# A change to a kernel

A Trainium2 kernel in raw Bass. Each change is traced through the code before it is run; then its result is given, and at the end why.

## The inputs

From the reference program:

~~~python
D_MODEL = 1024
BATCH = 1
SEQ = 1024
DEPTH = 1
PLE_DIM = 256
D_MIX = D_MODEL
GDN_HEADS = 4
GDN_DK = 128
GDN_DV = 128
GDN_QK_W = GDN_HEADS * GDN_DK
GDN_V_W = GDN_HEADS * GDN_DV
GDN_CONV = 4
GDN_CHUNK = 64
CONF_CH = D_MIX - GDN_V_W
CONF_WIDTH = 31
N_GROUPS = 8
EXPERTS_PER_GROUP = 8
N_EXPERTS = N_GROUPS * EXPERTS_PER_GROUP
TOP_K = 2
D_EXPERT = 256
MOE_BLOCK = 128
EPS = 1e-6
IN_COLS = 2 * GDN_QK_W + 2 * GDN_V_W + 2 * GDN_HEADS + 2 * CONF_CH
kernel_name = 'hybrid_gdn_conformer_hmoe_block'
_drawn_inputs = setup_inputs
def setup_inputs(seed: int = 0) -> dict:
    key = jax.random.key(seed)
    ks = jax.random.split(key, 24)
    f32 = jnp.float32
    def nrm(k, shape, scale):
        return jax.random.normal(k, shape, f32) * scale
    def gain(k, shape):
        return 1.0 + 0.05 * jax.random.normal(k, shape, f32)
    dt = jnp.exp(jax.random.uniform(ks[5], (DEPTH, GDN_HEADS), f32, np.log(1e-3), np.log(1e-1)))
    return {
        'x': nrm(ks[0], (BATCH, SEQ, D_MODEL), 1.0),
        'p': nrm(ks[1], (DEPTH, BATCH, SEQ, PLE_DIM), 1.0),
        'g_mix': gain(ks[2], (DEPTH, D_MODEL)),
        'w_in': nrm(ks[3], (DEPTH, D_MODEL, IN_COLS), D_MODEL ** -0.5),
        'w_conv_qkv': nrm(ks[4], (DEPTH, GDN_CONV, 2 * GDN_QK_W + GDN_V_W), GDN_CONV ** -0.5),
        'a_log': jnp.log(jax.random.uniform(ks[6], (DEPTH, GDN_HEADS), f32, 1.0, 16.0)),
        'dt_bias': dt + jnp.log(-jnp.expm1(-dt)),
        'g_gdn_out': gain(ks[7], (DEPTH, GDN_DV)),
        'b_glu': nrm(ks[8], (DEPTH, 2 * CONF_CH), 0.02),
        'w_conv_dw': nrm(ks[9], (DEPTH, CONF_WIDTH, CONF_CH), CONF_WIDTH ** -0.5),
        'b_conv_dw': nrm(ks[10], (DEPTH, CONF_CH), 0.02),
        'ln_conv_g': gain(ks[11], (DEPTH, CONF_CH)),
        'ln_conv_b': nrm(ks[12], (DEPTH, CONF_CH), 0.02),
        'w_out': nrm(ks[13], (DEPTH, D_MIX, D_MODEL), D_MIX ** -0.5),
        'g_moe': gain(ks[14], (DEPTH, D_MODEL)),
        'w_group_router': nrm(ks[15], (DEPTH, D_MODEL, N_GROUPS), D_MODEL ** -0.5),
        'w_expert_router': nrm(ks[16], (DEPTH, D_MODEL, N_EXPERTS), D_MODEL ** -0.5),
        'w_up': nrm(ks[17], (DEPTH, N_EXPERTS, D_MODEL, 2 * D_EXPERT), D_MODEL ** -0.5),
        'w_down': nrm(ks[18], (DEPTH, N_EXPERTS, D_EXPERT, D_MODEL), D_EXPERT ** -0.5),
        'g_ple': gain(ks[19], (DEPTH, D_MODEL)),
        'w_ple_gate': nrm(ks[20], (DEPTH, D_MODEL, D_MODEL), D_MODEL ** -0.5),
        'w_ple_proj': nrm(ks[21], (DEPTH, PLE_DIM, D_MODEL), PLE_DIM ** -0.5),
        'g_final': gain(ks[22], (D_MODEL,)),
    }
def setup_inputs(seed=0):
    import zlib
    import numpy as np
    out = dict(_drawn_inputs(seed))
    spreads = {}
    factors = {'b_glu': 3.714, 'ln_conv_b': 4.496, 'g_ple': 6.908}
    for name, (base, spread) in spreads.items():
        noise = np.random.default_rng([zlib.crc32(name.encode()), seed]).standard_normal(out[name].shape)
        drawn = base * np.exp(spread * noise) if base else spread * noise
        out[name] = __import__('jax').numpy.asarray(drawn.astype(out[name].dtype))
    for name, factor in factors.items():
        out[name] = (out[name] * factor).astype(out[name].dtype)
    return out
~~~

## The kernel

This version passes the check below. Parts that the changes do not touch are left out, as marked.

~~~python
from contextlib import ExitStack
import concourse.bass as bass
from concourse import mybir
P = 128
F32 = mybir.dt.float32
F32R = mybir.dt.float32r
F16 = mybir.dt.float16
BF16 = mybir.dt.bfloat16
I32 = mybir.dt.int32
ALU = mybir.AluOpType
ACT = mybir.ActivationFunctionType
AX = mybir.AxisListType
ds = bass.ds
# ... lines 14 to 18 left out
    def __init__(self, sem, names, credit=False):
        self.sem, self.names, self.next = sem, list(names), 0
# ... lines 21 to 30 left out
def hybrid_block_kernel(nc, x, p, g_mix, w_in, w_conv_qkv, a_log, dt_bias, g_gdn_out, b_glu,
                        w_conv_dw, b_conv_dw, ln_conv_g, ln_conv_b, w_out, g_moe, w_group_router,
                        w_expert_router, w_up, w_down, g_ple, w_ple_gate, w_ple_proj, g_final, out):
    T, D = x.shape[1], x.shape[2]
    NT, NJ = T // P, D // P
    H, DK = a_log.shape[1], g_gdn_out.shape[1]
    QKV = w_conv_qkv.shape[2]
    NQ = QKV // P
# ... lines 39 to 52 left out
    G2 = range(2)
    def sb(name, shape, dt=F32, ctx=None):
        return (ctx or top).enter_context(nc.sbuf_tensor(name, shape, dt))
    def psum(name, shape, dt=F32, ctx=None):
        return (ctx or top).enter_context(nc.psum_tensor(name, shape, dt))
    def sem(name):
        return top.enter_context(nc.semaphore(name))
    s_turn = sem("s_turn")
    def wait_alone(eng, sem_, value):
        eng.wait_ge(sem_, value)
        eng.sem_inc(s_turn, 1)
    def mm3(ps, lhs, rhs, first, last):
        for k, (a, b) in enumerate(((0, 0), (0, 1), (1, 0))):
            ins = nc.tensor.matmul(ps, lhs[a], rhs[b], start=first and k == 0, stop=last and k == 2)
        return ins
    with top:
        ident = sb("ident", [P, P])
# ... lines 70 to 73 left out
        qkvT = sb("qkvT", [P, NQ, T], ctx=proj)
# ... lines 75 to 87 left out
        def at_right(name, shape, dt=F32):
# ... lines 89 to 92 left out
        HF = [slice(0, 512), slice(512, 1024)]
# ... lines 94 to 102 left out
        def for_taps(name, shape, dt=F32):
# ... lines 104 to 125 left out
        kind = [n[0] for n in order]
# ... lines 127 to 150 left out
        with ExitStack() as c1:
# ... lines 152 to 186 left out
            def _(act):
# ... lines 188 to 212 left out
                def drain(b):
                    i, ps = num[b], ps_b[bank(b)]
                    if kind[b] == "u":
                        return
                    for h in G2:
# ... lines 218 to 224 left out
                        elif kind[b] == "z":
                            nc.scalar.activation(zT[:, i, HF[h]], ps[:, h, :], ACT.Copy).then_inc(a_drain, 1)
                        else:
# ... lines 228 to 232 left out
                            nc.scalar.activation(cin[c][:, KQ - 1 + 512 * h:KQ - 1 + 512 * (h + 1)], ps[:, h, :],
                                                 ACT.Copy).then_inc(a_drain, 1)
                def decay_inputs():
                    act.wait_ge(*p_steps.sem_at("ba"))
                    nc.scalar.activation(ba[:], ps_ba[:, :, 2 * H:4 * H], ACT.Copy).then_inc(*a_steps("ba"))
# ... lines 238 to 270 left out
                nc.scalar.activation(wba[:, :, 0:2 * H], wbraw[:], ACT.Copy).then_inc(*a_steps("ba_hi"))
# ... lines 272 to 282 left out
            def _(pool):
                done = 0
                def alone(ins):
# ... lines 286 to 288 left out
                    pool.wait_ge(g_mask, done)
# ... lines 290 to 298 left out
                for t in range(NT):
                    pool.wait_ge(a_sq, t + 1)
                    nc.gpsimd.tensor_scalar(ss[:, t:t + 1], ss[:, t:t + 1], 1.0 / D, EPS, ALU.mult, ALU.add).then_inc(*g_steps(f"ms{t}"))
# ... lines 302 to 320 left out
                for t in range(NT):
                    if t >= 2:
                        pool.wait_ge(*p_steps.sem_at(f"E{t - 2}"))
                    nc.gpsimd.tensor_tensor(GT[t % 2], sm["g"][:, t, :].unsqueeze(2).to_broadcast(F4),
                                            tri[:].unsqueeze(1).to_broadcast(F4), ALU.mult).then_inc(*g_steps(f"GT{t}"))
            @blk.vector
            def _(dve):
# ... lines 328 to 339 left out
                def low(t):
                    dve.wait_ge(a_hi, t + 1)
                    nc.vector.tensor_tensor(n1[1][:, :, t * P:(t + 1) * P], ps_x[t % 2],
                                            n1[0][:, :, t * P:(t + 1) * P].bitcast(F32), ALU.subtract).then_inc(v_lo, 1)
                def w_low(b):
                    dve.wait_ge(a_wh, b + 1)
                    nc.vector.tensor_tensor(wl[wslot(b)], wraw[b % 2][:], wh[wslot(b)].bitcast(F32),
                                            ALU.subtract).then_inc(v_low, 1)
# ... lines 348 to 368 left out
                nc.vector.tensor_tensor(wba[:, :, 2 * H:4 * H], wbraw[:], wba[:, :, 0:2 * H].bitcast(F32), ALU.subtract).then_inc(*v_steps("ba_lo"))
                dve.wait_ge(*a_steps.sem_at("vecs"))
                dve.wait_ge(*v_steps.sem_at("pad"))
                def gated(i, h):
# ... lines 373 to 375 left out
                    nc.vector.scalar_tensor_tensor(upad[:, KC - 1 + 512 * h:KC - 1 + 512 * (h + 1)], ps_b[bank(b)][:, h, :],
                                                   BGLU(i), gate[:, HF[h]], ALU.add, ALU.mult).then_inc(v_u, 1)
# ... lines 378 to 408 left out
                def softplus_inputs():
# ... lines 410 to 413 left out
                    nc.vector.tensor_tensor(sm["y"][:], ba[:, :, H:2 * H], dtb[:].unsqueeze(1).to_broadcast(hb), ALU.add).then_inc(*v_steps("y"))
# ... lines 415 to 426 left out
                    dve.wait_ge(*v_steps.sem_at("sp"))
# ... lines 428 to 513 left out
            def _(pe):
# ... lines 515 to 517 left out
                nc.tensor.transpose(ps_v[:, 1, 0:RV], vrow[0:RV, 1, :], ident[0:RV, 0:RV]).then_inc(*p_steps("vecs"))
# ... lines 519 to 531 left out
                def part(b, h, js):
                    w, ps = wslot(b), ps_b[bank(b)]
# ... lines 534 to 621 left out
        v_one = Steps(sem("dve_one"), ["ms", "rc", "bk"] + both("vb") + ["eq"] + both("c8", "cr") + ["ee"] + both("qk", "lt") + ["ec"] + elim)
# ... lines 623 to 629 left out
        with ExitStack() as c4:
# ... lines 631 to 674 left out
            def _(act):
# ... lines 676 to 684 left out
                def keys(i):
                    for g in G2:
# ... lines 687 to 689 left out
                        nc.scalar.activation(kt[i % 2][g][:], Bk[g][:], ACT.Copy).then_inc(*a_one(f"kt{g}"))
# ... lines 691 to 700 left out
                def blocks(i):
                    for g in G2:
# ... lines 703 to 705 left out
                        nc.scalar.activation(Y[g][:], A[g][0][:], ACT.Copy).then_inc(*a_one(f"y8{g}"))
                def kept(i, l):
                    for g in G2:
# ... lines 709 to 715 left out
                        else:
                            nc.scalar.activation(U[g][CK[1], :, CK[0]], A[g][0][CK[1], :, CK[1]], ACT.Copy).then_inc(*a_two(f"U{l}{g}"))
                def corner(i):
                    for g in G2:
                        act.wait_ge(*p_two.sem_at(f"Y6{g}", i))
                        nc.scalar.activation(Y[g][CK[0], :, CK[1]], A[g][1][CK[0], :, CK[0]], ACT.Copy, scale=-1.0).then_inc(*a_two(f"Y6{g}"))
# ... lines 722 to 733 left out
                def solved(i, g):
# ... lines 735 to 739 left out
                    nc.scalar.activation(va[:], Bk[1][:], ACT.Copy).then_inc(*a_two(f"va{g}"))
# ... lines 741 to 785 left out
            def _(pool):
                def scaled(i):
# ... lines 788 to 790 left out
                    for g in G2:
                        tab = dti[:, rows(i, g), :]
                        nc.gpsimd.tensor_tensor(tab, tab, brk[:, tile_of(i, g), :].unsqueeze(2).to_broadcast(F4), ALU.mult).then_inc(*g_one(f"dt{g}"))
                    for g in G2:
# ... lines 795 to 799 left out
                        nc.gpsimd.tensor_tensor(d8[g][:], dti[:, rows(i, g), :], blk8[:].unsqueeze(1).to_broadcast(F4), ALU.mult).then_inc(*g_one(f"d8{g}"))
                def level(i, l, g, to, done):
                    nc.gpsimd.tensor_tensor(to[:], LT[g][:], lev[:, l - 3:l - 2, :].to_broadcast(F4), ALU.mult).then_inc(*done)
# ... lines 803 to 829 left out
                def decayed(i, g):
# ... lines 831 to 833 left out
                    nc.gpsimd.tensor_tensor(Sg[:], S[g][:], gtc[:, rows(i, g)].unsqueeze(2).to_broadcast(F4), ALU.mult).then_inc(*g_two(f"Sg{g}"))
# ... lines 835 to 884 left out
            def _(dve):
# ... lines 886 to 906 left out
                def corners(i):
                    for g in G2:
                        dve.wait_ge(*p_one.sem_at(f"KK{g}", i))
                        dve.wait_ge(*g_one.sem_at(f"d8{g}", i))
                        nc.vector.tensor_tensor(d8[g][:], Bk[2 + g][:], d8[g][:], ALU.mult).then_inc(*v_one(f"c8{g}"))
                    for g in G2:
                        dve.wait_ge(*v_one.sem_at(f"c8{g}", i))
# ... lines 914 to 932 left out
                def start_blocks(i):
# ... lines 934 to 936 left out
                    nc.vector.tensor_copy(X8[:], dl8[:].unsqueeze(1).to_broadcast([P, 2 * H, BS])).then_inc(*v_one("ec"))
                def eliminate(i, columns):
                    for m in columns:
# ... lines 940 to 944 left out
                        nc.vector.tensor_tensor(X8[:, :, 0:m], X8[:, :, 0:m], tmp8[:, :, 0:m], ALU.subtract).then_inc(*v_one(f"ex{m}"))
# ... lines 946 to 969 left out
                def remainder(i, g):
# ... lines 971 to 975 left out
                    nc.vector.tensor_tensor(R[:], vb[i % 2][g][:], Bk[0][:], ALU.subtract).then_inc(*v_two(f"R{g}"))
# ... lines 977 to 1047 left out
            def _(pe):
# ... lines 1049 to 1059 left out
                def turn(i, c, g):
# ... lines 1061 to 1070 left out
                    heads(lambda h: nc.tensor.transpose(bank[:, h], qkvs[g][:, H * n + h], ident[:])).then_inc(*p_one(f"t{c}{g}"))
# ... lines 1072 to 1083 left out
                def blocks(i):
                    for g in G2:
# ... lines 1086 to 1088 left out
                        heads(lambda h: nc.tensor.transpose(A[g][0][:, h], X[g][:, h], ident[:])).then_inc(*p_one(f"Y8{g}"))
# ... lines 1090 to 1155 left out
                def turn_out(i, g):
# ... lines 1157 to 1161 left out
                    heads(lambda h: nc.tensor.transpose(Bk[g][:, h], on[g][:, h], ident[:])).then_inc(*p_two(f"ty{g}"))
# ... lines 1163 to 1271 left out
        def early(t, n):
            return isinstance(t, int) and t < n
        def tile(t):
            return hres[:, ds(t, 1), :] if not isinstance(t, int) else hres[:, t:t + 1, :]
        o_mh, o_ml, o_o0, o_o1, o_h0, o_h1, o_sq, o_ms, o_rs = (sem("out_" + n) for n in ("mh", "ml", "o0", "o1", "h0", "h1", "sq", "ms", "rs"))
        o_xn, o_T, o_xT, o_r, o_lg = (sem("out_" + n) for n in ("xn", "T", "xT", "r", "lg"))
        s_wo_hi, s_wo_lo = sem("s_wo_hi"), sem("s_wo_lo")
        s_wr, s_wrp, s_gb = sem("s_wr"), sem("s_wrp"), sem("s_gb")
        s_xr = [sem(f"s_xr{g}") for g in G2]
# ... lines 1281 to 1286 stand in the diff
            xr = [sb(f"xr{g}", [P, D], ctx=c5) for g in G2]
            xn2 = [sb(f"xn2{g}", [P, D], ctx=c5) for g in G2]
            xT = sb("xT", [P, NJ, P], ctx=c5)
            gB = sb("gB", [P, D], ctx=c5)
            wr = sb("wr", [P, NJ, NRP], ctx=c5)
            junk5 = sb("junk5", [P, D], BF16, c5)
            s1 = [sb(f"s1{g}", [P, 1], ctx=c5) for g in G2]
            r1 = [sb(f"r1{g}", [P, 1], ctx=c5) for g in G2]
            ps_o = psum("ps_o", [P, 2, 512], ctx=c5)
            ps_T = psum("ps_T", [P, NJ, P], ctx=c5)
            ps_r = psum("ps_r", [P, 512], ctx=c5)
            blk = c5.enter_context(nc.Block())
            @blk.sync
            def _(sp):
                for j in range(NWO, NJ):
                    sp.wait_ge(s_wo_lo, j - NWO + 1)
# ... lines 1303 to 1308 stand in the diff
                    else:
                        wait_alone(sp, o_h1, t + 1)
                        sp.dma_start(xr[g][:], x[0, ds((t + 2) * P, P), :]).then_inc(s_xr[g], 16)
                        wait_alone(sp, o_xn, t + 1)
                    sp.dma_start(xn_rows[ds(t * P, P), :], xn2[g][:]).then_inc(s_xn[g], 16)
# ... lines 1314 to 1317 left out
            def _(act):
# ... lines 1319 to 1322 left out
                def mix_high(t, g):
# ... lines 1324 to 1327 left out
                    nc.scalar.activation(mix[g][0][:, H:NJ, :], convT[:, :, tok], ACT.Copy).then_inc(o_mh, 1)
                def channels(t):
# ... lines 1330 to 1333 left out
                    nc.scalar.activation(xT[:, 4:8, :], ps_T[:, 4:8, :], ACT.Copy).then_inc(o_xT, 1)
                mix_high(0, 0)
                for j in range(NJ):
                    act.wait_ge(s_wo[j % NWO], 16 * (j // NWO + 2))
                    nc.scalar.activation(wo[0][:, j, :], wo_raw[j % NWO], ACT.Copy).then_inc(s_wo_hi, 1)
                def step(t, g, i, last):
# ... lines 1340 to 1345 left out
                    nc.scalar.activation(junk5[:].unsqueeze(1), tile(t), ACT.Square, scale=float(D) ** -0.5, accum_out=s1[g][:]).then_inc(o_sq, 1)
# ... lines 1347 to 1361 left out
            def _(dve):
                def mix_low(t, g):
# ... lines 1364 to 1366 left out
                    nc.vector.tensor_tensor(mix[g][1][:, H:NJ, :], convT[:, :, tok], mix[g][0][:, H:NJ, :].bitcast(F32),
                                            ALU.subtract).then_inc(o_ml, 1)
                def keep_logits(t):
                    dve.wait_ge(o_r, t + 1)
                    nc.vector.tensor_copy(logits[:, ds(t, 1), :], ps_r[:, 0:NR].unsqueeze(1)).then_inc(o_lg, 1)
                mix_low(0, 0)
                for j in range(NJ):
                    dve.wait_ge(s_wo_hi, j + 1)
                    nc.vector.tensor_tensor(wo[1][:, j, :], wo_raw[j % NWO], wo[0][:, j, :].bitcast(F32), ALU.subtract).then_inc(s_wo_lo, 1)
# ... lines 1376 to 1397 left out
            def _(pe):
# ... lines 1399 to 1405 left out
                def out_both():
                    for j in range(NJ):
                        pe.wait_ge(s_wo_lo, j + 1)
# ... lines 1409 to 1413 left out
                def transposes(t, g):
                    pe.wait_ge(o_xn, t + 1)
                    if not early(t, 1):
                        pe.wait_ge(o_xT, t)
                    for j in range(NJ):
                        last = nc.tensor.transpose(ps_T[:, j, :], xn2[g][:, j * P:(j + 1) * P], ident[:])
                    last.then_inc(o_T, 1)
# ... lines 1421 to 1451 left out
        def at_edge(name, shape, dt=F32):
            return edge.enter_context(nc.sbuf_tensor(name, shape, dt, side="right"))
        xg = [at_edge(f"xg{k}", [P, D]) for k in range(NS)]
        xg_x = at_edge("xg_x", [C, D])
# ... lines 1456 to 1458 left out
        def gather(to, count, index):
            nc.gpsimd.indirect_dma_start(to, None, xn_rows, bass.IndirectOffsetOnAxis(index, 0),
                                         bounds_check=T - 1, oob_is_err=False).then_inc(count, 16)
# ... lines 1462 to 1466 left out
        def fetch_up(sp, k, c, e):
            sp.dma_start(wup[k][c][:], up_p[:, e, :, :]).then_inc(s_up[k], 16)
# ... lines 1469 to 1474 stand in the diff
            i64 = sb("i64", [P, NE], ctx=c6)
            iP = sb("iP", [P, P], ctx=c6)
            iN = sb("iN", [P, NIP], ctx=c6)
            val = sb("val", [P, NT, 2], ctx=c6)
            stri = sb("stri", [P, P], BF16, c6)
            on16 = sb("on16", [P, P], BF16, c6)
            t8 = {n: sb("r8_" + n, W8, ctx=c6) for n in ("gd", "ge", "eq", "ca", "oh", "ing", "d", "e1", "c1", "o1", "d2", "e2", "c2")}
            t1 = {n: sb("r1_" + n, [P, NT, 1], ctx=c6) for n in ("gm", "gs", "gw", "gi", "m1", "i1", "m2", "i2", "ex", "dn", "rc")}
            t2 = {n: sb("r2_" + n, [P, NT, 2], ctx=c6) for n in ("ev", "rank", "m", "slot", "ovk", "pk", "a", "b", "c", "up", "ep", "pair", "mp", "mn")}
            big = sb("r_big", [P, NT, NG, 8], ctx=c6)
            oh = sb("r_oh", [P, NT, 2, NE], BF16, c6)
            ohs = sb("r_ohs", [P, NT, NE], BF16, c6)
            rt = sb("r_rt", [P, NT, NE], ctx=c6)
            w4 = sb("r_w4", [P, NT, 2, NE], ctx=c6)
            nxa, nex, cum, ovs, one64 = (sb("r_" + n, [P, NE], ctx=c6) for n in ("nxa", "nex", "cum", "ovs", "one64"))
            itf = sb("r_itf", [P, 2 * NT, NIP], ctx=c6)
            it16 = sb("r_it16", [P, 2 * NT, NIP], F16, c6)
            sl16 = sb("r_sl16", [P, 2 * NT, P], F16, c6)
# ... lines 1493 to 1501 stand in the diff
            def _(sp):
                for k in range(NS):
# ... lines 1504 to 1508 left out
            def _(dve):
                done = 0
                def then(ins, name=None):
                    nonlocal done
                    done += 1
                    ins.then_inc(s_rv, 1)
                    dve.wait_ge(s_rv, done)
# ... lines 1516 to 1601 left out
            def _(pool):
# ... lines 1603 to 1620 left out
                    nc.gpsimd.tensor_copy(gi[k][:], gidx[:, k:k + 1]).then_inc(s_idx, 1)
                for k in range(NS):
                    pool.wait_ge(s_idx, k + 1)
# ... lines 1624 to 1635 stand in the diff
                for t in range(NT):
                    last = nc.tensor.matmul(ps_tot[:, 0:NE], on16[:], ohs[:, t, :], start=t == 0, stop=t == NT - 1)
                last.then_inc(s_rp, 1)
                earlier = ps_pre[:].rearrange("p t e -> p (t e)")
                nc.tensor.matmul(earlier, stri[:], flat, start=True, stop=False)
# ... lines 1641 to 1653 stand in the diff
        N_X, N_0 = 3, 7
        wring.close()
        wgs = ExitStack()
        def pieces(first_, last_):
# ... lines 1658 to 1690 stand in the diff
            xgT_x = sb("xgT_x", [P, NJ, C], ctx=c7)
            sil_x = sb("sil_x", [C, FE], ctx=c7)
            hb_x = sb("hb_x", [C, FE], ctx=c7)
            hT_x = sb("hT_x", [P, NJF, C], ctx=c7)
            ye_x = qkvT[0:C, NT + 1, :]
# ... lines 1696 to 1700 left out
            ye = [qkvT[:, NT + 2 + k, :] for k in range(NS)]
            ps_x = [psum(f"ps_xg{h}", [P, NJ // 2, P], ctx=c7) for h in G2]
            ps_u = [psum(f"ps_u{k}", [P, 2 * FE], ctx=c7) for k in range(NS)]
            ps_h = psum("ps_hx", [P, NJF, 2 * P], ctx=c7)
# ... lines 1705 to 1716 left out
            def _(sp):
                def fetch_over(v):
                    e = sp.value_load(eov[0:1, ds(v, 1)], min_val=0, max_val=NE - 1)
                    wait_alone(sp, s_od, v + 1)
                    sp.dma_start(wup_x[:], up_p[:, ds(e, 1), :, :]).then_inc(s_oup, 16)
                    sp.dma_start(wdn_x[:], dn_p[:, ds(e, 1), :, :]).then_inc(s_odn, 16)
                def fetch_pairs(first_, last_):
                    with sp.Fori(first_, last_) as i:
                        for k in range(NS):
# ... lines 1726 to 1730 left out
                            for c in G2:
                                fetch_down(sp, k, c, ds(p + NS + NPR * c, 1))
# ... lines 1733 to 1741 left out
                for j in range(NWJ):
                    if j >= NRAW:
                        sp.wait_ge(s_wg_lo, j - NRAW + 1)
# ... lines 1745 to 1753 stand in the diff
                        sp.dma_start(gF, g_final.unsqueeze(0).partition_broadcast(P)).then_inc(s_gfin, 16)
                for k in range(NS):
                    sp.wait_ge(s_sto[k], 16 * NIT)
# ... lines 1757 to 1762 stand in the diff
                    nc.gpsimd.tensor_copy(gi[k][:], gidx[:, p]).then_inc(s_idx, 1)
                    wait_alone(pool, s_idx, count)
                    gather(xg[k][:], s_gat[k], gi[k][:, 0:1])
                def scatter(k, p, count):
                    nc.gpsimd.tensor_copy(si[k][:], sidx[:, p]).then_inc(s_idx, 1)
                    wait_alone(pool, s_idx, count)
                    nc.gpsimd.indirect_dma_start(y_rows, bass.IndirectOffsetOnAxis(si[k][:, 0:1], 0), ye[k], None,
                                                 bounds_check=2 * T - 1, oob_is_err=False).then_inc(s_sto[k], 16)
                def turn(i, k):
                    p = NS * i + k
                    wait_alone(pool, s_T, p - NS + 1)
                    fetch_tokens(k, ds(p, 1), 2 * p - NS + 1)
# ... lines 1775 to 1777 left out
                def over_tokens(v):
                    nc.gpsimd.tensor_copy(gi_x[:], gidx[0:C, ds(NPR + v, 1)]).then_inc(s_oidx, 1)
# ... lines 1780 to 1786 left out
                with pool.If(n_over > 0):
                    with pool.Fori(0, n_over) as v:
                        nc.gpsimd.tensor_copy(si_x[:], sidx[0:C, ds(NPR + v, 1)]).then_inc(s_oidx, 1)
# ... lines 1790 to 1792 left out
                        nc.gpsimd.indirect_dma_start(y_rows, bass.IndirectOffsetOnAxis(si_x[:, 0:1], 0), ye_x, None,
                                                     bounds_check=2 * T - 1, oob_is_err=False).then_inc(s_osto, 16)
# ... lines 1795 to 1805 left out
            def _(act):
                def tokens(k, p):
                    act.wait_ge(s_T, p + 1)
                    nc.scalar.activation(xgT[k][:, 0:HJ, :], ps_x[0][:], ACT.Copy).then_inc(s_x0, 1)
                def silu(k, p, rows=slice(0, P)):
                    act.wait_ge(s_u, p + 1)
# ... lines 1812 to 1819 stand in the diff
                    silu(k, p)
                    if not last:
                        tokens(1 - k, p + 1)
                    result(k, p, None if isinstance(i, int) and i == 0 else 16 * i)
                def weights_high(j):
                    act.wait_ge(s_wg[j % NRAW], 16 * (j // NRAW + 1))
                    nc.scalar.activation(wg[0][j], wg_raw[j % NRAW], ACT.Copy).then_inc(s_wg_hi, 1)
# ... lines 1827 to 1833 left out
                with act.If(n_over > 0):
                    with act.Fori(0, n_over) as v:
                        act.wait_ge(s_oT, v + 1)
                        nc.scalar.activation(xgT_x[:, 0:HJ, :], ps_x[0][:, :, 0:C], ACT.Copy).then_inc(s_ox0, 1)
# ... lines 1838 to 1840 left out
                        nc.scalar.activation(ye_x[:, HF[0]], ps_y[HC[0], 0, :], ACT.Copy).then_inc(s_oy0, 1)
# ... lines 1842 to 1857 left out
            def _(dve):
# ... lines 1859 to 1866 left out
                def hidden_turned(k, p):
                    dve.wait_ge(s_hT, p + 1)
                    if not first(p, NS):
                        dve.wait_ge(s_d, p - NS + 1)
# ... lines 1871 to 1878 stand in the diff
                    hidden(k, p)
                    if not last:
# ... lines 1881 to 1883 left out
                def weights_low(j):
                    dve.wait_ge(s_wg_hi, j + 1)
                    nc.vector.tensor_tensor(wg[1][j], wg_raw[j % NRAW], wg[0][j].bitcast(F32), ALU.subtract).then_inc(s_wg_lo, 1)
# ... lines 1887 to 1893 left out
                with dve.If(n_over > 0):
                    with dve.Fori(0, n_over) as v:
# ... lines 1896 to 1902 left out
                        nc.vector.tensor_copy(ye_x[:, HF[1]], ps_y[HC[0], 1, :]).then_inc(s_oy1, 1)
# ... lines 1904 to 1921 left out
            def _(pe):
# ... lines 1923 to 2005 left out
                    for k in range(NS):
                        pair(i, k)
# ... lines 2008 to 2015 stand in the diff
        with ExitStack() as c8:
# ... lines 2017 to 2032 stand in the diff
                    if last_pair(t):
                        sp.wait_ge(f_out, t + 1)
# ... lines 2035 to 2042 stand in the diff
                for g in G2:
                    sp.wait_ge(s_fo[g], 16 * NT // 2)
            @blk.scalar
            def _(act):
                def square(t, g, n):
                    nc.scalar.activation(junk8[n][:].unsqueeze(1), tile(t), ACT.Square, scale=float(D) ** -0.5,
                                         accum_out=s8[n][g][:]).then_inc((f_sqa, f_sqb)[n], 1)
                def square_ahead(t, g):
                    if not early(t, 1):
                        act.wait_ge(f_sqa, t)
                    wait_alone(act, f_y2, t + 1)
                    square(t, g, 0)
                def high(t, g):
# ... lines 2056 to 2066 stand in the diff
                def step(t, g, i, last):
                    act.wait_ge(f_g0, t + 1)
                    nc.scalar.activation(hn[g][:, HF[0]], ps_g[:, 0, :], ACT.Sigmoid).then_inc(f_sg0, 1)
                    if not last:
                        high(t + 1, 1 - g)
                    act.wait_ge(f_g1, t + 1)
                    nc.scalar.activation(hn[g][:, HF[1]], ps_g[:, 1, :], ACT.Sigmoid).then_inc(f_sg1, 1)
                    if not early(t, 1):
                        act.wait_ge(f_sqb, t)
                    wait_alone(act, f_h3, t + 1)
# ... lines 2077 to 2096 left out
            def _(dve):
                def add_experts(t, g, i):
                    def gate(k):
                        return gates[:, ds(t, 1), k:k + 1].squeeze(1)
                    dve.wait_ge(s_fy[g], 16 + 16 * i)
                    nc.vector.scalar_tensor_tensor(tile(t), yy[g].unsqueeze(1), gate(0), tile(t), ALU.mult, ALU.add).then_inc(f_y1, 1)
                    dve.wait_ge(s_fz[g], 16 + 16 * i)
                    dve.wait_ge(f_y1, t + 1)
                    nc.vector.scalar_tensor_tensor(tile(t), yz[g].unsqueeze(1), gate(1), tile(t), ALU.mult, ALU.add).then_inc(f_y2, 1)
                def scale(t, g):
                    dve.wait_ge(f_rsa, t + 1)
# ... lines 2108 to 2118 stand in the diff
                scale(0, 0)
                low(0, 0)
                def step(t, g, i, last):
# ... lines 2122 to 2130 stand in the diff
                    half(1)
                    dve.wait_ge(f_m1, t + 1)
                    nc.vector.tensor_tensor(tile(t), tile(t), hn[g][:].unsqueeze(1), ALU.add).then_inc(f_h3, 1)
# ... lines 2134 to 2136 left out
                    if not early(t, 2):
                        dve.wait_ge(s_fo[g], 16 * i)
                    nc.vector.scalar_tensor_tensor(ho[g].unsqueeze(1), tile(t), r8[1][g][:], gF.unsqueeze(1), ALU.mult, ALU.mult).then_inc(f_out, 1)
# ... lines 2140 to 2181 stand in the diff
        proj.close()
INS = ["x", "p", "g_mix", "w_in", "w_conv_qkv", "a_log", "dt_bias", "g_gdn_out", "b_glu", "w_conv_dw",
       "b_conv_dw", "ln_conv_g", "ln_conv_b", "w_out", "g_moe", "w_group_router", "w_expert_router",
       "w_up", "w_down", "g_ple", "w_ple_gate", "w_ple_proj", "g_final"]
def kernel(**inputs):
# ... lines 2187 to 2196 left out
    shape = tuple(inputs["x"].shape)
# ... lines 2198 to 2201 left out
~~~

## The check

Each version is built for the chip and then run in the instruction-level simulator with its race detector on. The run must end, and the outputs must be finite and agree with the reference within bounds. A version can fail by a data race, a semaphore race, a deadlock, NaN or inf, wrong values, a read of memory that it has not written, or a refusal by the build. The simulator fills memory that was never written with NaN and refuses most reads of bytes that still belong to an earlier tile. The race detector takes semaphore waits and drains, with what follows from them, as order. Queue order serves between TensorE's matmuls and transposes, except in the row-tile case below; on another engine it does not order a compute instruction's write after an earlier compute instruction's read, whatever the distance. It also counts as data races, when nothing orders them, two engines on one PSUM bank and 32-partition quadrant, reads included; two matmuls from different row tiles of one tiling mode into one bank and quadrant; and two Pool instructions in which different Q7 cores both read or both write the same 16 partitions, the cores being counted from each operand's start partition. A wait on an engine's compute instruction covers its earlier compute instructions. Most reads of SBUF or PSUM bytes last written under another tensor's name are refused, padding included.

## Change 1, to the kernel above

~~~diff
--- before.py
+++ after.py
@@ -1281,6 +1281,12 @@
         s_xn = [sem(f"s_xn{g}") for g in G2]
         s_half = sem("s_half")
         NRP = 96
+        PD = p.shape[3]
+        NJP = PD // P
+        pp_rows = nc.dram_tensor("pp_rows", (T, D), F32, kind="Internal").ap()
+        p_all = qkvT[:, NT + 2:NT + 4, :].rearrange("p a (t d) -> p (a t) d", d=PD)
+        wpp = qkvT[:, NT:NT + 2, :]
+        s_pin = sem("s_pin")
         with ExitStack() as c5:
             wo = [sb(f"wo_{n}", [P, NJ, D], F32R, c5) for n in ("hi", "lo")]
             mix = [[sb(f"mix_{n}{g}", [P, NJ, P], F32R, c5) for n in ("hi", "lo")] for g in G2]
@@ -1303,6 +1309,9 @@
                     sp.dma_start(wo_raw[j % NWO], w_out[0, j * P:(j + 1) * P, :]).then_inc(s_wo[j % NWO], 16)
                 for g in G2:
                     sp.dma_start(xr[g][:], x[0, g * P:(g + 1) * P, :]).then_inc(s_xr[g], 16)
+                sp.wait_ge(s_wo_lo, NJ)
+                sp.dma_start(p_all, p[0, 0].rearrange("(t q) d -> q t d", q=P)).then_inc(s_pin, 16)
+                sp.dma_start(wpp, w_ple_proj[0].rearrange("(j q) n -> q j n", q=P)).then_inc(s_pin, 16)
                 def step(t, g, i, last):
                     if last_pair(t):
                         sp.wait_ge(o_xn, t + 1)
@@ -1469,6 +1478,8 @@
         def fetch_down(sp, k, c, e):
             sp.dma_start(wdn[k][c], dn_p[:, e, :, :]).then_inc(s_dn[k], 16)
         s_iota, s_rv, s_ra, s_rp = sem("s_iota"), sem("s_rv"), sem("s_ra"), sem("s_rp")
+        e_T, e_pT, e_pp, e_out = (sem("ple_" + n) for n in ("T", "pT", "pp", "out"))
+        s_pps, s_ppl = [sem(f"s_pps{k}") for k in G2], sem("s_ppl")
         W8 = [P, NT, NG]
         with ExitStack() as c6:
             i8 = sb("i8", [P, 8], ctx=c6)
@@ -1493,9 +1504,14 @@
             ta, te, tg = (sb("r_" + n, [P, NIP], ctx=c6) for n in ("ta", "te", "tg"))
             ce = sb("r_ce", [1, NOV, NE], BF16, c6)
             cf = sb("r_cf", [1, NOV], ctx=c6)
+            pT = [sb(f"pT{k}", [P, NJP, P], ctx=c6) for k in G2]
+            ppo = [sb(f"ppo{k}", [P, D], ctx=c6) for k in G2] * (NT // 2 - 1) + [qkvT[:, NT + 2 + k, :] for k in G2]
+            ps_pp = [psum(f"ps_pp{k}", [P, 2, 512], ctx=c6) for k in G2]
+            ps_pT = psum("ps_pT", [P, 512], ctx=c6)
             ps_pre = psum("ps_pre", [P, NT, NE], ctx=c6)
             ps_tot = psum("ps_tot", [P, 512], ctx=c6)
             ps_tab = psum("ps_tab", [P, 512], ctx=c6)
+            pq = ps_pT[:, 0:PD].rearrange("p (j c) -> p j c", j=NJP)
             blk = c6.enter_context(nc.Block())
             at = {}
             @blk.sync
@@ -1624,12 +1640,56 @@
                     gather(xg[k][:], s_gat[k], gi[k][:, 0:1])
             @blk.scalar
             def _(act):
+                def p_turned(t):
+                    act.wait_ge(e_T, t + 1)
+                    if t >= 2:
+                        act.wait_ge(e_pp, t - 1)
+                    nc.scalar.activation(pT[t % 2][:], pq, ACT.Copy).then_inc(e_pT, 1)
+                def p_out(t):
+                    act.wait_ge(e_pp, t + 1)
+                    if 2 <= t < NT - 2:
+                        act.wait_ge(s_pps[t % 2], 16 * (t // 2))
+                    out_ = ppo[t] if t >= NT - 2 else ppo[t][:]
+                    nc.scalar.activation(out_, ps_pp[t % 2][:].rearrange("p h n -> p (h n)"), ACT.Copy).then_inc(e_out, 1)
+                    act.wait_ge(e_out, t + 1)
+                    act.dma_start(pp_rows[t * P:(t + 1) * P, :], out_).then_inc(s_pps[t % 2] if t < NT - 2 else s_ppl, 16)
                 act.wait_ge(s_rv, at["gd"])
                 nc.scalar.activation(t8["ge"][:], t8["gd"][:], ACT.Exp).then_inc(s_ra, 1)
+                p_turned(0)
+                p_turned(1)
                 act.wait_ge(s_rv, at["m2"])
                 nc.scalar.activation(t1["ex"][:], t1["m2"][:], ACT.Exp).then_inc(s_ra, 1)
+                p_out(0)
+                for t in range(2, NT):
+                    p_turned(t)
+                    p_out(t - 1)
+                p_out(NT - 1)
+                for k in G2:
+                    act.wait_ge(s_pps[k], 16 * (NT // 2 - 1))
             @blk.tensor
             def _(pe):
+                def p_turn(t):
+                    if t:
+                        pe.wait_ge(e_pT, t)
+                    for j in range(NJP):
+                        last = nc.tensor.transpose(pq[:, j, :], p_all[:, t, j * P:(j + 1) * P], ident[:])
+                    last.then_inc(e_T, 1)
+                def p_product(t):
+                    pe.wait_ge(e_pT, t + 1)
+                    if t >= 2:
+                        pe.wait_ge(e_out, t - 1)
+                    for h in G2:
+                        for j in range(NJP):
+                            last = nc.tensor.matmul(ps_pp[t % 2][:, h, :], pT[t % 2][:, j, :], wpp[:, j, HF[h]], start=j == 0, stop=j == NJP - 1)
+                    last.then_inc(e_pp, 1)
+                def p_products(first_, last_):
+                    for t in range(first_, last_):
+                        if t + 1 < NT:
+                            p_turn(t + 1)
+                        p_product(t)
+                pe.wait_ge(s_pin, 32)
+                p_turn(0)
+                p_products(0, 2)
                 pe.wait_ge(s_iota, 9)
                 pe.wait_ge(s_rv, at["ohs"])
                 flat = ohs[:].rearrange("p t e -> p (t e)")
@@ -1641,13 +1701,15 @@
                 for t in range(1, NT):
                     last = nc.tensor.matmul(earlier[:, NE * t:], on16[:], flat[:, :NE * (NT - t)], start=False, stop=t == NT - 1)
                 last.then_inc(s_rp, 1)
+                p_products(2, 5)
                 pe.wait_ge(s_rv, at["onehots"])
                 for n in range(2 * NT):
                     last = nc.tensor.matmul(ps_tab[:, 0:NIP], sl16[:, n, :], it16[:, n, :], start=n == 0, stop=n == 2 * NT - 1)
                 last.then_inc(s_rp, 1)
+                p_products(5, NT)
         wup_x = sb("wup_x", [P, NJ, 2 * FE], ctx=wring)
         wdn_x = sb("wdn_x", [P, NJF, D], ctx=wring)
-        NWJ = NJ + p.shape[3] // P
+        NWJ = NJ
         NRAW, NAHEAD = 4, 2
         s_wg = [sem(f"s_wg{s}") for s in range(NRAW)]
         s_wg_hi, s_wg_lo = sem("s_wg_hi"), sem("s_wg_lo")
@@ -1658,33 +1720,31 @@
             return {j: [sb(f"wg{j}_{n}", [P, D], F32R, wgs) for n in ("hi", "lo")] for j in range(first_, last_)}
         homes = pieces(N_X, N_0)
         homes.update(pieces(N_0, NWJ))
-        sb("wg_skip", [P, 2 * D], ctx=wgs)
+        ppr = [sb(f"ppr{g}", [P, D], ctx=wgs) for g in G2]
+        sb("wg_skip", [P, 4 * D], ctx=wgs)
         homes.update(pieces(0, N_X))
         wg = [[homes[j][n][:] for j in range(NWJ)] for n in G2]
         def wrow(j):
-            j -= p.shape[3] // P
-            return w_ple_gate[0, j * P:(j + 1) * P, :] if j >= 0 else w_ple_proj[0, p.shape[3] + j * P:p.shape[3] + (j + 1) * P, :]
-        p_tok = p
+            return w_ple_gate[0, j * P:(j + 1) * P, :]
         s_sto = [sem(f"s_sto{k}") for k in range(NS)]
         s_T, s_x0, s_x1, s_u, s_sil, s_h, s_hT, s_hx, s_d, s_y0, s_y1 = (
             sem("moe_" + n) for n in ("T", "x0", "x1", "u", "sil", "h", "hT", "hx", "d", "y0", "y1"))
         s_ogat, s_oup, s_odn, s_osto, s_oidx = (sem("over_" + n) for n in ("gat", "up", "dn", "sto", "idx"))
         s_oT, s_ox0, s_ox1, s_ou, s_osil, s_oh, s_ohT, s_ohx, s_od, s_oy0, s_oy1 = (
             sem("over_" + n) for n in ("T", "x0", "x1", "u", "sil", "h", "hT", "hx", "d", "y0", "y1"))
-        PD = p.shape[3]
-        NJP = PD // P
         s_gfin = sem("s_gfin")
         s_fy = [sem(f"s_fy{g}") for g in G2]
         s_fz = [sem(f"s_fz{g}") for g in G2]
         s_fp = [sem(f"s_fp{g}") for g in G2]
         yy = [convT[:, g, :] for g in G2]
         yz = [convT[:, 2 + g, :] for g in G2]
-        pin = [sb(f"pin{g}", [P, PD], ctx=wgs) for g in G2]
         gP = zT[:, 2, :]
         gF = zT[:, 3, :]
         def fetch_rows(sp, t, g):
             for y, k, there in ((yy[g], 0, s_fy[g]), (yz[g], 1, s_fz[g])):
                 sp.dma_start(y.unsqueeze(1), y_rows[ds(k * T + t * P, P), :].unsqueeze(1)).then_inc(there, 16)
+        def fetch_ple(sp, t, g):
+            sp.dma_start(ppr[g][:].unsqueeze(1), pp_rows[ds(t * P, P), :].unsqueeze(1)).then_inc(s_fp[g], 16)
         with ExitStack() as c7:
             gi_x = sb("gi_x", [C, 1], I32, c7)
             si_x = sb("si_x", [C, 1], I32, c7)
@@ -1745,9 +1805,6 @@
                     elif j >= NAHEAD:
                         sp.wait_ge(s_T, NPR - NRAW + j + 1)
                     sp.dma_start(wg_raw[j % NRAW], wrow(j)).then_inc(s_wg[j % NRAW], 16)
-                    if j == NAHEAD:
-                        for g in G2:
-                            sp.dma_start(pin[g][:], p_tok[0, 0, g * P:(g + 1) * P, :]).then_inc(s_fp[g], 16)
                     if j == NRAW:
                         sp.wait_ge(s_d, NPR - 1)
                         sp.dma_start(gP, g_ple.partition_broadcast(P)).then_inc(s_gfin, 16)
@@ -1757,6 +1814,9 @@
                 sp.wait_ge(s_d, NPR)
                 for g in G2:
                     fetch_rows(sp, g, g)
+                sp.wait_ge(s_ppl, 32)
+                for g in G2:
+                    fetch_ple(sp, g, g)
             @blk.gpsimd
             def _(pool):
                 def fetch_tokens(k, p, count):
@@ -1812,8 +1872,7 @@
                     nc.scalar.activation(sil[k][rows], ps_u[k][rows, 0:FE], ACT.Silu).then_inc(s_sil, 1)
                 def result(k, p, free, rows=slice(0, P)):
                     act.wait_ge(s_d, p + 1)
-                    if free is not None:
-                        act.wait_ge(s_sto[k], free)
+                    act.wait_ge(s_sto[k], free) if free is not None else act.wait_ge(s_ppl, 32)
                     nc.scalar.activation(ye[k][rows, HF[0]], ps_y[rows, 0, :], ACT.Copy).then_inc(s_y0, 1)
                 def pair(i, k, last=False):
                     p = NS * i + k
@@ -1871,8 +1930,7 @@
                     nc.vector.tensor_copy(hT[k][:], ps_h[:, :, 0:P]).then_inc(s_hx, 1)
                 def result(k, p, free, rows=slice(0, P)):
                     dve.wait_ge(s_d, p + 1)
-                    if free is not None:
-                        dve.wait_ge(s_sto[k], free)
+                    dve.wait_ge(s_sto[k], free) if free is not None else dve.wait_ge(s_ppl, 32)
                     nc.vector.tensor_copy(ye[k][rows, HF[1]], ps_y[rows, 1, :]).then_inc(s_y1, 1)
                 def pair(i, k, last=False):
                     p = NS * i + k
@@ -2008,8 +2066,7 @@
                 for k in range(NS):
                     pair(NIT - 1, k, k == NS - 1)
         f_y1, f_y2, f_sqa, f_msa, f_rsa, f_hn, f_T, f_hi, f_lo = (sem("fin_" + n) for n in ("y1", "y2", "sqa", "msa", "rsa", "hn", "T", "hi", "lo"))
-        f_Tp, f_phi, f_plo = (sem("fin_" + n) for n in ("Tp", "phi", "plo"))
-        f_pp, f_g0, f_g1, f_sg0, f_sg1, f_m0, f_m1, f_h3 = (sem("fin_" + n) for n in ("pp", "g0", "g1", "sg0", "sg1", "m0", "m1", "h3"))
+        f_g0, f_g1, f_sg0, f_sg1, f_m0, f_m1, f_h3 = (sem("fin_" + n) for n in ("g0", "g1", "sg0", "sg1", "m0", "m1", "h3"))
         f_sqb, f_msb, f_rsb, f_out = (sem("fin_" + n) for n in ("sqb", "msb", "rsb", "out"))
         s_fo = [sem(f"s_fo{g}") for g in G2]
         edge.close()
@@ -2017,16 +2074,12 @@
             hn = [sb(f"hn{g}", [P, D], ctx=c8) for g in G2]
             ho = [zT[:, g, :] for g in G2]
             hx = [[sb(f"hx_{n}{g}", [P, NJ, P], F32R, c8) for n in ("hi", "lo")] for g in G2]
-            px = [[sb(f"px_{n}{g}", [P, NJP, P], F32R, c8) for n in ("hi", "lo")] for g in G2]
             junk8 = [sb(f"junk8{n}", [P, D], BF16, ctx=c8) for n in "ab"]
             s8 = [[sb(f"s8{n}{g}", [P, 1], ctx=c8) for g in G2] for n in "ab"]
             r8 = [[sb(f"r8{n}{g}", [P, 1], ctx=c8) for g in G2] for n in "ab"]
             ps_g = psum("ps_gate", [P, 2, 512], ctx=c8)
-            ps_p = psum("ps_pp", [P, 2, 512], ctx=c8)
             ps_h = psum("ps_hT", [P, NJ, P], ctx=c8)
-            ps_q = psum("ps_pT", [P, 512], ctx=c8)
             blk = c8.enter_context(nc.Block())
-            pq = ps_q[:, 0:PD].rearrange("p (j c) -> p j c", j=NJP)
             @blk.sync
             def _(sp):
                 def step(t, g, i, last):
@@ -2035,8 +2088,8 @@
                     else:
                         wait_alone(sp, f_y2, t + 1)
                         fetch_rows(sp, t + 2, g)
-                        wait_alone(sp, f_T, t + 1)
-                        sp.dma_start(pin[g][:], p[0, 0, ds((t + 2) * P, P), :]).then_inc(s_fp[g], 16)
+                        wait_alone(sp, f_m1, t + 1)
+                        fetch_ple(sp, t + 2, g)
                         wait_alone(sp, f_out, t + 1)
                     sp.dma_start(out[0, ds(t * P, P), :], ho[g]).then_inc(s_fo[g], 16)
                 over_tiles(sp, step)
@@ -2056,11 +2109,7 @@
                     act.wait_ge(f_T, t + 1)
                     if not early(t, 2):
                         act.wait_ge(f_g1, t - 1)
-                    if not early(t, 1):
-                        nc.scalar.activation(px[g][0][:], pq, ACT.Copy)
                     nc.scalar.activation(hx[g][0][:], ps_h[:], ACT.Copy).then_inc(f_hi, 1)
-                act.wait_ge(f_Tp, 1)
-                nc.scalar.activation(px[0][0][:], pq, ACT.Copy).then_inc(f_phi, 1)
                 square_ahead(0, 0)
                 square_ahead(1, 1)
                 high(0, 0)
@@ -2108,11 +2157,7 @@
                     nc.vector.scalar_tensor_tensor(hn[g][:].unsqueeze(1), tile(t), r8[0][g][:], gP.unsqueeze(1), ALU.mult, ALU.mult).then_inc(f_hn, 1)
                 def low(t, g):
                     dve.wait_ge(f_hi, t + 1)
-                    if not early(t, 1):
-                        nc.vector.tensor_tensor(px[g][1][:], pq, px[g][0][:].bitcast(F32), ALU.subtract)
                     nc.vector.tensor_tensor(hx[g][1][:], ps_h[:], hx[g][0][:].bitcast(F32), ALU.subtract).then_inc(f_lo, 1)
-                dve.wait_ge(f_phi, 1)
-                nc.vector.tensor_tensor(px[0][1][:], pq, px[0][0][:].bitcast(F32), ALU.subtract).then_inc(f_plo, 1)
                 add_experts(0, 0, 0)
                 add_experts(1, 1, 0)
                 dve.wait_ge(s_gfin, 32)
@@ -2122,9 +2167,10 @@
                     if not last:
                         scale(t + 1, 1 - g)
                     def half(h):
-                        dve.wait_ge(f_pp, t + 1)
+                        if h == 0:
+                            dve.wait_ge(s_fp[g], 16 + 16 * i)
                         dve.wait_ge((f_sg0, f_sg1)[h], t + 1)
-                        nc.vector.tensor_tensor(hn[g][:, HF[h]], hn[g][:, HF[h]], ps_p[:, h, :], ALU.mult).then_inc((f_m0, f_m1)[h], 1)
+                        nc.vector.tensor_tensor(hn[g][:, HF[h]], hn[g][:, HF[h]], ppr[g][:, HF[h]], ALU.mult).then_inc((f_m0, f_m1)[h], 1)
                     half(0)
                     if not last:
                         low(t + 1, 1 - g)
@@ -2140,42 +2186,29 @@
                 over_tiles(dve, step)
             @blk.tensor
             def _(pe):
-                def turn_p(g):
-                    for j in range(NJP):
-                        last = nc.tensor.transpose(pq[:, j, :], pin[g][:, j * P:(j + 1) * P], ident[:])
-                    return last
-                def transposes(t, g, i):
-                    pe.wait_ge(s_fp[g], 16 + 16 * i)
+                def transposes(t, g):
                     pe.wait_ge(f_hn, t + 1)
                     if not early(t, 1):
                         pe.wait_ge(f_lo, t)
-                        turn_p(g)
                     for j in range(NJ):
                         last = nc.tensor.transpose(ps_h[:, j, :], hn[g][:, j * P:(j + 1) * P], ident[:])
                     last.then_inc(f_T, 1)
-                def product(ps, x_, j0, n, h, done):
-                    for j in range(n):
-                        last = mm3(ps[:, h, :], [x_[0][:, j, :], x_[1][:, j, :]],
-                                   [wg[0][j0 + j][:, HF[h]], wg[1][j0 + j][:, HF[h]]], j == 0, j == n - 1)
-                    if done:
-                        last.then_inc(done, 1)
-                pe.wait_ge(s_fp[0], 16)
-                turn_p(0).then_inc(f_Tp, 1)
-                pe.wait_ge(f_plo, 1)
-                product(ps_p, px[0], 0, NJP, 0, None)
-                product(ps_p, px[0], 0, NJP, 1, f_pp)
-                transposes(0, 0, 0)
+                def product(x_, h, done):
+                    for j in range(NJ):
+                        last = mm3(ps_g[:, h, :], [x_[0][:, j, :], x_[1][:, j, :]],
+                                   [wg[0][j][:, HF[h]], wg[1][j][:, HF[h]]], j == 0, j == NJ - 1)
+                    last.then_inc(done, 1)
+                transposes(0, 0)
                 def step(t, g, i, last):
                     pe.wait_ge(f_lo, t + 1)
                     if not early(t, 1):
-                        pe.wait_ge(f_m0, t)
-                        product(ps_p, px[g], 0, NJP, 0, None)
-                        pe.wait_ge(f_m1, t)
-                        product(ps_p, px[g], 0, NJP, 1, f_pp)
-                    product(ps_g, hx[g], NJP, NJ, 0, f_g0)
+                        pe.wait_ge(f_sg0, t)
+                    product(hx[g], 0, f_g0)
                     if not last:
-                        transposes(t + 1, 1 - g, i + g)
-                    product(ps_g, hx[g], NJP, NJ, 1, f_g1)
+                        transposes(t + 1, 1 - g)
+                    if not early(t, 1):
+                        pe.wait_ge(f_sg1, t)
+                    product(hx[g], 1, f_g1)
                 over_tiles(pe, step)
         wgs.close()
         route.close()
~~~

### Trace

**1. The diff in order.**
- c5 setup: `PD`=256, `NJP`=2, DRAM `pp_rows`, `p_all` on `qkvT` rows 10-11, `wpp` on rows 8-9, `s_pin`.
- c5 SP: a wait on `s_wo_lo` 8, then two loads.
- Before c6: `e_T, e_pT, e_pp, e_out`, `s_pps[2]`, `s_ppl`.
- c6 tensors: `pT`, `ppo`, PSUM `ps_pp[2]`, `ps_pT`.
- c6 ACT and PE: transposes, products, copies out and stores.
- After c6: `NWJ` 10→8; `ppr` added, `wg_skip` 2D→4D, `pin` removed; `wrow` is gate only.
- c7: `pin` loads go, `fetch_ple` arrives, the first `result` waits on `s_ppl`.
- c8: `px`, `ps_p`, `ps_q` and `f_Tp/f_phi/f_plo/f_pp` go; `half` reads `ppr`; PE waits on `f_sg0/f_sg1`.

**2. Shapes and loads.** NQ = 1536/128 = 12 and NT = 8, so rows 8-11 exist. `p_all` merges [P,2,(4·256)] into [P,8,256], matching `p[0,0]` as q t d. `wpp` [P,2,1024] matches `(j q) n -> q j n`. Both loads add to `s_pin`, and PE waits for 32, the full sum, so neither partial fill can satisfy it.

**3. Are rows 8-11 free when loaded?** If `wo_raw` lies there, its readers are ACT (`s_wo_hi`) and then DVE (`s_wo_lo`, after waiting on `s_wo_hi`). `sp.wait_ge(s_wo_lo, NJ)` covers all eight pieces, and the raw DMAs precede them through `s_wo`. SP issued every `w_out` and first `xr` load before this wait, so it does not starve the chain. The placement of `wo_raw` and `hres` is left out.

**4. PSUM in c6.** `ps_pp` takes 2×2 banks, `ps_pT` 1, `ps_pre` 8·64 words = 1, `ps_tot` 1, `ps_tab` 1: eight banks of 2 KiB exactly. The printed c6 allocations show no other. c4's visible `A` and `Bk` banks belong to an earlier context. Each matmul output `ps_pp[..][:, h, :]` is 512 fp32, one bank, and its j==0 starts its own group. Here two open groups never share a bank, so the limit on the Trainium skill's page on PSUM, that two groups open at once in one bank and quadrant cannot both start, is kept.

**5. PE and ACT by hand.** Do they lock?
- PE: `p_turn(0)` gives e_T=1; `p_turn(1)` needs e_pT 1.
- ACT: after "gd" and its Exp, `p_turned(0)` gives e_pT=1, and `p_turned(1)` takes e_T=2. PE then does product 0 (e_pp=1), `p_turn(2)` (e_T=3), product 1 (e_pp=2), and goes to the routing matmuls.
- ACT does the second Exp before `p_out(0)`, so DVE has both Exps without any further product. ACT then runs `p_turned(2)` (e_T 3, e_pp 1), `p_out(1)`, and stops at `p_turned(3)` for e_T 4.
- PE, after "ohs": `p_turn(3)` needs e_pT 3, present; product 2 needs e_out 1, present. Middle trip t=4: `p_turn(5)` needs e_pT 5; product 4 needs e_out 3, which is `p_out(2)`, after e_pp 3.
- PE then waits for "onehots"; ACT stops at `p_turned(6)` with nothing DVE needs from it in the printed lines. Last trip t=7 has no turn, needs e_pT 8 and e_out 6. `p_out(7)` needs e_pp 8.

No cycle appears.

**6. Reuse in that pipeline.** `pq`: PE rewrites only after e_pT t, ACT's read. `pT[t%2]`: ACT rewrites after `e_pp, t - 1`, product t-2. `ps_pp[t%2]`: PE waits `e_out, t - 1`, copy t-2. `ppo` for t=2 waits `s_pps[0]` 16, t=4 waits 32, t=3 and 5 likewise on `s_pps[1]`; only one store per semaphore is in flight. The store follows `act.wait_ge(e_out, t + 1)`, which gives completion, not just issue.

**7. Does `ppo[6]` overwrite live `p_all`?** The list has six entries plus rows 10 and 11. Row 10 holds tiles 0-3 and row 11 tiles 4-7. `p_out(6)` waits for e_pp 7; product 6 comes after `p_turn(7)` on PE, and a wait on it covers earlier PE instructions. So every transpose has read both rows. The name is still `qkvT`, and the DMA that filled it is ordered through `s_pin`.

**8. Stores into c7.** ACT waits 48 on each `s_pps` (tiles 0,2,4 and 1,3,5). The last two stores, still reading rows 10-11, are outstanding. The first `ye` writers on ACT and DVE take `wait_ge(s_ppl, 32)` when `free` is None; the printed ACT call passes None for i=0. SP waits `s_ppl` 32 before `fetch_ple`, so the DRAM read follows all eight stores, the six others through ACT's end-of-block waits. The DVE call site is left out.

**9. Weight homes.** Before: seven pieces of 8 KiB plus 8 KiB skip = 64 KiB. After: five pieces (40) + `ppr` (8) + skip (16) = 64 KiB. Pieces 0-2 stay at the same offset, 3-7 too. `ppr` overlays old up-weight space, but is written only after `sp.wait_ge(s_d, NPR)`, when the last down product, and with it every earlier pair matmul, has finished. `j == NRAW` = 4 is still below 8, so `s_gfin` still gets its increments. Interleaving of `weights_high` is left out.

**10. c8 waits that vanished.** `f_m0/f_m1` guarded `ps_p`, now gone. For `ps_g`, bank 0 needs sigmoid t-1: `pe.wait_ge(f_sg0, t)`; bank 1 has `f_sg1, t`. `transposes(t + 1)` still has `f_lo, t+1`. DVE's `f_pp` is subsumed: `f_sg0` t+1 follows `f_g0`, a later PE instruction. Products use `wg` 0-7, matching the gate-only `wrow`.

**11. `ppr` in c8.** Tile 0: s_fp[0] 16; tile 2: i=1, 32, issued after `f_m1` 1; tile 6: 64, after `f_m1` 5. `f_m1` is the second half, covering the first, so the reload cannot meet a reader. `half(1)` is covered by `half(0)`'s wait on the same engine. SP's order `f_y2`, `f_m1`, `f_out` follows DVE's order, so no lock.

**12. Could dropping `f_m0/f_m1` expose `hn`?** `scale(t+1)` rewrites `hn[1-g]`, last read by DVE's add at t-1. ACT waits `f_h3` before its later square, whose statistic (`rsb`) feeds `r8[1]`, used by DVE's `f_out` instruction. The exact wait line is left out, but PE's removed waits did not carry it.

**13. Operands and space.** The new c6 matmul and transpose operands are all fp32 in SBUF with outputs in PSUM; ACT reads 1024 fp32 from PSUM, below the 4K limit on the Trainium skill's ScalarE page. `half` reads two SBUF inputs both starting at partition 0. c6 grows by 2·1 + 2·4 = 10 KiB; the resident total cannot be formed from the print. Eight semaphores come, four go; the total is not printed.

**14. Weighing.** No fault was found in order, slots, counts or values. The riskiest new access is the reuse of rows 10-11, first by `ppo[6..7]`, closed by `act.wait_ge(e_pp, t + 1)`, then by `ye`, closed by the `s_ppl` waits. Residual risk is SBUF space in c6 and the left-out placements. The forecast is that the version will pass.

Verdict before the run: it passes the check (chance of passing: 81 in 100).

### Result

The version passed the check. It also gave the right result on a Trainium2 chip.

## Why change 1 passed

A near version failed with a semaphore race:

~~~text
SemaphoreRace: Activation (I-6253) waits for semaphore $186 s_pps >= 16, which can be met by Activation (I-6240) (incremented it to 16) and also by Activation (I-6247) (incremented it to 32): on hardware the wait may pass after either.
~~~

From that version to this one:

~~~diff
--- before.py
+++ after.py
@@ -1480,5 +1480,5 @@
         s_iota, s_rv, s_ra, s_rp = sem("s_iota"), sem("s_rv"), sem("s_ra"), sem("s_rp")
         e_T, e_pT, e_pp, e_out = (sem("ple_" + n) for n in ("T", "pT", "pp", "out"))
-        s_pps, s_ppl = sem("s_pps"), sem("s_ppl")
+        s_pps, s_ppl = [sem(f"s_pps{k}") for k in G2], sem("s_ppl")
         W8 = [P, NT, NG]
         with ExitStack() as c6:
@@ -1649,9 +1649,9 @@
                     act.wait_ge(e_pp, t + 1)
                     if 2 <= t < NT - 2:
-                        act.wait_ge(s_pps, 16 * (t - 1))
+                        act.wait_ge(s_pps[t % 2], 16 * (t // 2))
                     out_ = ppo[t] if t >= NT - 2 else ppo[t][:]
                     nc.scalar.activation(out_, ps_pp[t % 2][:].rearrange("p h n -> p (h n)"), ACT.Copy).then_inc(e_out, 1)
                     act.wait_ge(e_out, t + 1)
-                    act.dma_start(pp_rows[t * P:(t + 1) * P, :], out_).then_inc(s_pps if t < NT - 2 else s_ppl, 16)
+                    act.dma_start(pp_rows[t * P:(t + 1) * P, :], out_).then_inc(s_pps[t % 2] if t < NT - 2 else s_ppl, 16)
                 act.wait_ge(s_rv, at["gd"])
                 nc.scalar.activation(t8["ge"][:], t8["gd"][:], ACT.Exp).then_inc(s_ra, 1)
@@ -1665,5 +1665,6 @@
                     p_out(t - 1)
                 p_out(NT - 1)
-                act.wait_ge(s_pps, 16 * (NT - 2))
+                for k in G2:
+                    act.wait_ge(s_pps[k], 16 * (NT // 2 - 1))
             @blk.tensor
             def _(pe):
@@ -2203,8 +2204,9 @@
                     if not early(t, 1):
                         pe.wait_ge(f_sg0, t)
-                        pe.wait_ge(f_sg1, t)
                     product(hx[g], 0, f_g0)
                     if not last:
                         transposes(t + 1, 1 - g)
+                    if not early(t, 1):
+                        pe.wait_ge(f_sg1, t)
                     product(hx[g], 1, f_g1)
                 over_tiles(pe, step)
~~~

The easiest place to break was the run of stores to `pp_rows`, which ACT issues and which complete later. For tiles 0 to 5 `ppo` has two buffers, so a store must finish before ACT overwrites its buffer two tiles on; tiles 6 and 7 go to two rows of `qkvT`.

The near version counted the six early stores on one semaphore. Its wait for t=2 was `16 * (t - 1)` = 16, meant for the store of tile 0. The store of tile 1 was already issued and raised the same semaphore. The message says this: the wait for `s_pps >= 16` can be met by I-6240 or also by I-6247; that these are the stores of tiles 0 and 1 is likely. The Trainium skill's DMA page gives the rule: one semaphore per in-flight slot, because two DMAs in flight can fill one count together.

Here `s_pps[t % 2]` takes tiles 0, 2, 4 and tiles 1, 3, 5. Before t=2 waits for `16 * (t // 2)` = 16 on `s_pps[0]`, only tile 0's store has raised it; t=4 waits for 32. So each semaphore has one store in flight.

Tiles 6 and 7 share `s_ppl`, but every printed wait on it asks for 32, the full sum. The move of `f_sg1` in the near diff is not named by the message.

The trace in hindsight. Step 6 decided it: "only one store per semaphore is in flight" is what the near version lacked; step 8 closed the last two stores through `s_ppl` 32. The count in step 13, "Eight semaphores come, four go", is right. The diff adds `s_pin`, four `e_` names, two `s_pps` and `s_ppl`, which is eight, and removes `f_Tp`, `f_phi`, `f_plo` and `f_pp`, which is four. Steps 3, 8, 9 and 12 rested partly on left-out lines: the placement of `wo_raw`, DVE's call site, `weights_high` and the `rsb` wait. The result settles the doubts about SBUF space and the semaphore total for this build.

To carry over. When a change adds double-buffered DMA stores, check that, for each wait on a partial count, every increment the wait does not count is ordered after the wait or after the increments it counts, or that the wait asks for the full sum of all issued.
